# Differential attention and mLSTM branches, gated, merged, projected and normalised

A Trainium2 kernel in Tile, and a series of changes to it. Each change is traced through the code, then its result is given.

The kernel normalises and transposes x into split high and low halves `hh` and `hl`, then forms all projections as three-term matmuls from weights split the same way. Four mLSTM heads run chunk by chunk, and four attention heads follow through `score`, `combine`, `turn` and `weigh`. During attention, `weave` pulls steps of the generators in `fill` (gates, projections, `gate_z`) between the attention steps, and `pin` keeps every matmul and transpose in program order. Each head's gated output is stored to `y_d`, later split by `split_y`, and consumed by two `merge_pass` calls before the output projection. Buffers are tagged slots: most `tp` tags have one slot, "A", "B" and "I" have two, `raw` has two, and `wh`, `wl`, `acc` and `m` have three.

## The inputs

The reference program's inputs, by name, type and shape:

~~~text
x: float32 [1, 1024, 1024]
norm_pre: float32 [1, 1024]
norm_post: float32 [1, 1024]
w_in: float32 [1, 1024, 6664]
b_if: float32 [1, 8]
conv_qk: float32 [1, 4, 1024]
lambda_qk: float32 [1, 4, 64]
norm_a: float32 [1, 512]
norm_b: float32 [1, 512]
w_a: float32 [1, 512, 1024]
w_b: float32 [1, 512, 1024]
w_out: float32 [1, 1024, 1024]
~~~

## The kernel

This version passes the check below.

~~~python
import math
from contextlib import ExitStack
import concourse.bass as bass
import concourse.tile as tile
from concourse import mybir
from concourse._compat import with_exitstack
from concourse.masks import make_identity
F32 = mybir.dt.float32
F32R = mybir.dt.float32r
AF = mybir.ActivationFunctionType
ALU = mybir.AluOpType
PSUM = bass.MemoryType.PSUM
DRAM = bass.MemoryType.DRAM
P = 128
S = 1024
D = 1024
KT = D // P
NT = S // P
EPS = 1e-6
LAM_INIT = 0.8 - 0.6 * math.exp(-0.3 * 0)
NEG = -1.0e30
QA, KA, VA, ZA = 0, 512, 1024, 1536
QB, KB, VB, OB, ZB = 2048, 2560, 3072, 3584, 4096
GATES, GA, GB = 4608, 4616, 5640
NG = 8
CW = 264
WARM = 15
FB = 3
FW = (1.0, 0.6, 1.3, 1.0)
GB_AT = ((), (0, 1), (2, 3), (4, 5, 6, 7))
SUPPLY = (41.0, 51.0, 51.0, 51.0)
@with_exitstack
def kernel_body(
    ctx: ExitStack,
    tc: tile.TileContext,
    x: bass.AP,
    norm_pre: bass.AP,
    norm_post: bass.AP,
    w_in: bass.AP,
    b_if: bass.AP,
    conv_qk: bass.AP,
    lambda_qk: bass.AP,
    norm_a: bass.AP,
    norm_b: bass.AP,
    w_a: bass.AP,
    w_b: bass.AP,
    w_out: bass.AP,
    out: bass.AP,
):
    nc = tc.nc
    cp = ctx.enter_context(tc.tile_pool(name="cp", bufs=1))
    hp = ctx.enter_context(tc.tile_pool(name="hp", bufs=1))
    wp = ctx.enter_context(tc.tile_pool(name="wp", bufs=3))
    pp = ctx.enter_context(tc.tile_pool(name="pp", bufs=4))
    tp = ctx.enter_context(tc.tile_pool(name="tp", bufs=1))
    sp = ctx.enter_context(tc.tile_pool(name="sp", bufs=2))
    dp = ctx.enter_context(tc.tile_pool(name="dp", bufs=1, space=DRAM))
    ps_acc = ctx.enter_context(tc.tile_pool(name="ps_acc", bufs=3, space=PSUM))
    ps_s = ctx.enter_context(tc.tile_pool(name="ps_s", bufs=1, space=PSUM))
    ps_m = ctx.enter_context(tc.tile_pool(name="ps_m", bufs=3, space=PSUM))
    w_in_v = w_in[0].rearrange("(k p) n -> p k n", p=P)
    w_a_v = w_a[0].rearrange("(k p) n -> p k n", p=P)
    w_b_v = w_b[0].rearrange("(k p) n -> p k n", p=P)
    w_out_v = w_out[0].rearrange("(k p) n -> p k n", p=P)
    ordered = [False]
    def pin(ins):
        if ordered[0]:
            tc.keep_in_program_order(ins)
    def mm(*args, **kw):
        pin(nc.tensor.matmul(*args, **kw))
    def tr(**kw):
        pin(nc.tensor.transpose(**kw))
    def acc(name):
        return ps_acc.tile([P, 512], F32, tag="acc", name=name)
    def misc(name):
        return ps_m.tile([P, 512], F32, tag="m", name=name)
    def drain(gen):
        for _ in gen:
            pass
    def load_raw(name, shape, parts):
        raw = wp.tile(shape, F32, tag="raw", name=f"raw_{name}", bufs=2)
        for dst, src in parts:
            nc.sync.dma_start(dst(raw), src)
        return raw
    def split_raw(name, shape, raw, pool=None, tags=("wh", "wl"), bufs=3):
        pool = wp if pool is None else pool
        hi = pool.tile(shape, F32R, tag=tags[0], name=f"wh_{name}", bufs=bufs)
        lo = pool.tile(shape, F32R, tag=tags[1], name=f"wl_{name}", bufs=bufs)
        nc.scalar.copy(hi, raw)
        nc.vector.tensor_sub(lo, raw, hi.bitcast(F32))
        return hi, lo
    def load_split(name, shape, parts, **kw):
        return split_raw(name, shape, load_raw(name, shape, parts), **kw)
    def load_cols(name, view, c0, nk=KT):
        return load_split(
            name, [P, nk, P], [(lambda r: r, view[:, :, c0 : c0 + P])]
        )
    ident = cp.tile([P, P], F32, name="ident")
    make_identity(nc, ident)
    hh = hp.tile([P, KT, S], F32R, tag="hh", name="hh")
    hl = hp.tile([P, KT, S], F32R, tag="hl", name="hl")
    x_tags = ("I", "I", "J", "H")
    x_tiles = []
    def load_x(tt):
        xt = tp.tile([P, D], F32, tag=x_tags[tt % 4], name=f"x_{tt}",
                     bufs=2 if x_tags[tt % 4] == "I" else 1)
        for n0 in range(0, D, 512 if tt == 0 else D):
            n1 = n0 + (512 if tt == 0 else D)
            nc.sync.dma_start(xt[:, n0:n1], x[0, tt * P : (tt + 1) * P, n0:n1])
        x_tiles.append(xt)
    def half_parts(chunk, half):
        ks = slice(half * 4, half * 4 + 4)
        if chunk == 0:
            return CW, [
                (lambda r: r[:, :, 0:NG], w_in_v[:, ks, GATES : GATES + NG]),
                (lambda r: r[:, :, NG:CW], w_in_v[:, ks, VB : VB + 256]),
            ]
        c0 = {1: VB + 256, 2: OB, 3: OB + 256, 4: VA, 5: VA + 256}[chunk]
        return 256, [(lambda r: r, w_in_v[:, ks, c0 : c0 + 256])]
    def load_chunk(chunk, **kw):
        raws = []
        for half in range(2):
            n, parts = half_parts(chunk, half)
            raws.append(load_raw(f"c{chunk}_{half}", [P, 4, n], parts))
        def split():
            return n, [
                split_raw(f"c{chunk}_{half}", [P, 4, n], raws[half], **kw) for half in range(2)
            ]
        return split
    ones = cp.tile([P, P], F32, name="ones")
    nc.vector.memset(ones, 1.0)
    load_x(0)
    wst = cp.tile([P, 1], F32, name="wst")
    nc.scalar.activation(wst, ones[:, 0:1], AF.Square)
    pw = ps_s.tile([P, S], F32, tag="S", name="warm")
    for _ in range(WARM):
        nc.tensor.matmul(pw[:, 0:P], ones, ones, start=True, stop=True)
    npre = tp.tile([P, D], F32, tag="N", name="npre")
    nc.sync.dma_start(npre, norm_pre[0].partition_broadcast(P))
    chunk0 = load_chunk(0)
    load_x(1)
    chunk1 = load_chunk(1, pool=tp, tags=("A", "B"), bufs=2)
    scr = tp.tile([P, S], F32, tag="L", name="scr")
    lqk, lj, rows = scr[:, 0:256], scr[:, 256:320], scr[0:40, 320:448]
    uT, muT, gwT = scr[0:32, 448:576], scr[0:32, 576:832], scr[0:64, 832:960]
    nc.sync.dma_start(rows[0:32, :], conv_qk[0].rearrange("t (b p) -> (t b) p", p=P))
    nc.sync.dma_start(rows[32:36, :], norm_a[0].rearrange("(b p) -> b p", p=P))
    nc.sync.dma_start(rows[36:40, :], norm_b[0].rearrange("(b p) -> b p", p=P))
    bif = cp.tile([P, NG], F32, name="bif")
    nc.sync.dma_start(bif, b_if[0].partition_broadcast(P))
    nc.sync.dma_start(
        lqk, lambda_qk[0].rearrange("a b -> (a b)").partition_broadcast(P)
    )
    mhalf = cp.tile([P, 8], F32, name="mhalf")
    nc.gpsimd.memset(mhalf, -0.5)
    tri = cp.tile([P, P], F32, name="tri")
    nc.gpsimd.affine_select(
        out=tri, in_=ones, pattern=[[1, P]], compare_op=ALU.is_ge, fill=0.0,
        base=0, channel_multiplier=-1,
    )
    mask = cp.tile([P, P], F32, name="mask")
    nc.gpsimd.memset(mask, 0.0)
    nc.gpsimd.affine_select(
        out=mask, in_=mask, pattern=[[1, P]], compare_op=ALU.is_ge, fill=NEG,
        base=0, channel_multiplier=-1,
    )
    def norm_tile(tt):
        xt = x_tiles[tt]
        junk = tp.tile([P, D], F32, tag="K", name=f"xj_{tt}")
        st = sp.tile([P, 3], F32, tag="xst", name=f"xst_{tt}")
        parts = ((0, 512), (512, D)) if tt == 0 else ((0, D),)
        nc.scalar.activation(
            junk[:, : parts[0][1]], xt[:, : parts[0][1]], AF.Square, accum_out=st[:, 0:1]
        )
        if tt == 0:
            nc.vector.tensor_tensor_reduce(
                out=junk[:, 512:], in0=xt[:, 512:], in1=xt[:, 512:], scale=1.0, scalar=0.0,
                op0=ALU.mult, op1=ALU.add, accum_out=st[:, 1:2],
            )
            nc.vector.tensor_add(st[:, 0:1], st[:, 0:1], st[:, 1:2])
        nc.vector.tensor_scalar(st[:, 1:2], st[:, 0:1], 1.0 / D, EPS, ALU.mult, ALU.add)
        nc.gpsimd.tensor_tensor(st[:, 2:3], st[:, 1:2], mhalf[:, 0:1], ALU.pow)
        for n0, n1 in parts:
            nc.vector.scalar_tensor_tensor(
                out=xt[:, n0:n1], in0=xt[:, n0:n1], scalar=st[:, 2:3], in1=npre[:, n0:n1],
                op0=ALU.mult, op1=ALU.mult,
            )
        for half in range(2):
            pt = misc(f"xT_{tt}_{half}")
            for j in range(4):
                tr(
                    out=pt[:, j * P : (j + 1) * P],
                    in_=xt[:, (half * 4 + j) * P : (half * 4 + j + 1) * P],
                    identity=ident,
                )
            dst = (slice(None), slice(half * 4, half * 4 + 4), slice(tt * P, (tt + 1) * P))
            src = pt.rearrange("p (k t) -> p k t", k=4)
            nc.scalar.copy(hh[dst], src)
            nc.vector.tensor_sub(hl[dst], src, hh[dst].bitcast(F32))
    def tok_mm(chunk, tt):
        n, halves = chunk
        ps = acc("tok")
        ts_ = slice(tt * P, (tt + 1) * P)
        seq = [(half, k, i) for half in range(2) for k in range(4) for i in range(3)]
        if tt == 0:
            seq.sort(key=lambda e: (e[0], e[2], e[1]))
        for n_, (half, k, i) in enumerate(seq):
            a, b = ((hh, 0), (hl, 0), (hh, 1))[i]
            mm(
                ps[:, :n], a[:, half * 4 + k, ts_], halves[half][b][:, k, :],
                start=(n_ == 0), stop=(n_ == len(seq) - 1),
            )
            if n_ % 8 == 7:
                yield 0.85
        return ps
    gt = cp.tile([P, NG, NT], F32, name="gt")
    def big(name, shape, dtype=F32):
        return pp.tile(shape, dtype, tag="p", name=name)
    vb = [big(f"vb_{i}", [P, NT, 2, P + 1]) for i in range(2)]
    so = [big(f"so_{i}", [P, NT, 2, P + 1]) for i in range(2)]
    for i in range(2):
        nc.gpsimd.memset(vb[i][:, :, :, P : P + 1], 1.0)
        nc.gpsimd.memset(so[i][:, :, :, P : P + 1], 0.0)
    def tok_pass(ch, chunk, tt):
        ps = yield from tok_mm(chunk, tt)
        src = ps[:, 0:256].rearrange("p (h e) -> p h e", h=2)
        if ch == 0:
            nc.vector.tensor_add(gt[:, :, tt], ps[:, 0:NG], bif)
            nc.vector.tensor_copy(
                vb[0][:, tt, :, 0:P], ps[:, NG:CW].rearrange("p (h e) -> p h e", h=2)
            )
        elif ch == 1:
            nc.scalar.copy(vb[1][:, tt, :, 0:P], src)
        elif ch < 4:
            nc.scalar.activation(so[ch - 2][:, tt, :, 0:P], src, AF.Tanh, scale=0.5)
        else:
            nc.scalar.copy(va[ch - 4][:, tt], src)
    norm_tile(0)
    chunk0 = chunk0()
    for tt in range(NT):
        if tt + 2 < NT:
            load_x(tt + 2)
        if tt + 1 < NT:
            norm_tile(tt + 1)
        if tt == 0:
            chunk1 = chunk1()
        drain(tok_pass(0, chunk0, tt))
        drain(tok_pass(1, chunk1, tt))
    cols = cp.tile([P, 40], F32, name="cols")
    pc = misc("rowsT")
    tr(out=pc[:, 0:40], in_=rows, identity=ident[0:40, 0:40])
    nc.vector.tensor_scalar(cols[:, 0:32], pc[:, 0:32], 0.5, None, ALU.mult)
    nc.vector.tensor_scalar(cols[:, 32:36], pc[:, 32:36], 0.5 * (1.0 - LAM_INIT), None, ALU.mult)
    nc.vector.tensor_scalar(cols[:, 36:40], pc[:, 36:40], 0.5, None, ALU.mult)
    lam_s = cp.tile([P, 4], F32, name="lam_s")
    neglam = cp.tile([P, 1], F32, name="neglam")
    for i in range(2):
        nc.vector.tensor_tensor_reduce(
            out=lj, in0=lqk[:, i * 128 : i * 128 + 64], in1=lqk[:, i * 128 + 64 : i * 128 + 128],
            scale=1.0, scalar=0.0, op0=ALU.mult, op1=ALU.add, accum_out=lam_s[:, i : i + 1],
        )
    nc.scalar.activation(lam_s[:, 2:4], lam_s[:, 0:2], AF.Exp)
    nc.vector.tensor_sub(neglam, lam_s[:, 3:4], lam_s[:, 2:3])
    nc.vector.tensor_scalar(neglam, neglam, -LAM_INIT, None, ALU.add)
    ig = gt[:, 0:4, :].rearrange("p h c -> p (h c)")
    fg = gt[:, 4:8, :].rearrange("p h c -> p (h c)")
    def g32(name, n=32):
        return cp.tile([P, n], F32, name=name)
    ga_abs, ga_y, ga_w, ga_c, lf = (g32(f"gs{i}") for i in range(5))
    nc.vector.scalar_tensor_tensor(out=ga_abs, in0=fg, scalar=-1.0, in1=fg, op0=ALU.mult, op1=ALU.max)
    nc.scalar.activation(ga_y, ga_abs, AF.Exp, scale=-1.0)
    nc.vector.tensor_scalar(ga_w, ga_y, 1.0, None, ALU.add)
    nc.scalar.activation(lf, ga_w, AF.Ln)
    nc.vector.tensor_scalar(ga_c, ga_w, -1.0, None, ALU.add)
    nc.vector.tensor_sub(ga_c, ga_y, ga_c)
    nc.vector.tensor_add(lf, lf, ga_c)
    nc.vector.scalar_tensor_tensor(out=lf, in0=fg, scalar=0.0, in1=lf, op0=ALU.min, op1=ALU.subtract)
    pb = misc("gcum")
    mm(pb[:, 0:32], tri, lf, start=True, stop=True)
    mm(pb[:, 32:64], ones, lf, start=True, stop=True)
    bb = g32("bb", 64)
    nc.vector.tensor_copy(bb, pb[:, 0:64])
    b_c, bL = bb[:, 0:32], bb[:, 32:64]
    u_c = g32("u_c")
    nc.vector.tensor_sub(u_c, ig, b_c)
    pu = misc("uT")
    tr(out=pu[0:32, 0:P], in_=u_c, identity=ident)
    nc.vector.tensor_copy(uT, pu[0:32, 0:P])
    nc.vector.tensor_tensor_scan(
        out=muT[:, 0:P], data0=uT, data1=uT, initial=-3.0e38, op0=ALU.max, op1=ALU.max
    )
    nc.vector.tensor_copy(muT[:, P : 2 * P], muT[:, P - 1 : P].to_broadcast([32, P]))
    pm = misc("mu")
    tr(out=pm[:, 0:32], in_=muT[:, 0:P], identity=ident[0:32, 0:32])
    mm(pm[:, 32:64], muT[:, P : 2 * P], ident[0:32, 0:32], start=True, stop=True)
    mend, mprev, bLmu = g32("mend"), g32("mprev"), g32("bLmu")
    nc.vector.tensor_add(bLmu, bL, pm[:, 32:64])
    for h in range(4):
        hs = slice(h * 8, h * 8 + 8)
        nc.vector.tensor_tensor_scan(
            out=mend[:, hs], data0=bL[:, hs], data1=bLmu[:, hs], initial=0.0,
            op0=ALU.add, op1=ALU.max,
        )
    mend_v = mend.rearrange("p (h c) -> p h c", h=4)
    mprev_v = mprev.rearrange("p (h c) -> p h c", h=4)
    nc.vector.memset(mprev_v[:, :, 0:1], 0.0)
    nc.vector.tensor_copy(mprev_v[:, :, 1:8], mend_v[:, :, 0:7])
    gw = g32("gw", 64)
    gexp = g32("gexp", 96)
    g_c, wi_c = gw[:, 0:32], gw[:, 32:64]
    em_c, wk_c, dec_c = gexp[:, 0:32], gexp[:, 32:64], gexp[:, 64:96]
    nc.vector.tensor_tensor(g_c, mprev, pm[:, 0:32], ALU.max)
    nc.vector.tensor_sub(wi_c, mprev, g_c)
    nc.scalar.activation(wi_c, wi_c, AF.Exp)
    nc.vector.scalar_tensor_tensor(out=em_c, in0=b_c, scalar=-1.0, in1=g_c, op0=ALU.mult, op1=ALU.subtract)
    nc.vector.tensor_sub(dec_c, bL, mend)
    nc.vector.tensor_add(wk_c, u_c, dec_c)
    nc.vector.tensor_add(dec_c, dec_c, mprev)
    nc.scalar.activation(gexp, gexp, AF.Exp)
    nc.vector.tensor_scalar(wk_c, wk_c, P ** -0.5, None, ALU.mult)
    pg = misc("gwT")
    tr(out=pg[0:64, 0:P], in_=gw, identity=ident)
    nc.vector.tensor_copy(gwT, pg[0:64, 0:P])
    gw_d = dp.tile([64, P], F32, name="gw_d")
    nc.sync.dma_start(gw_d, gwT)
    def proj_half(wt, half):
        wh, wl = wt
        ps = acc("proj")
        ts_ = slice(half * 512, half * 512 + 512)
        for k in range(KT):
            for j, (a, b) in enumerate(((wh, hh), (wh, hl), (wl, hh))):
                mm(
                    ps, a[:, k, :], b[:, k, ts_],
                    start=(k == 0 and j == 0), stop=(k == KT - 1 and j == 2),
                )
            if k % 2:
                yield 1.28
        return ps
    y_d = dp.tile([8, P, S], F32, name="y_d")
    def proj_raw(name, col, tag, pad):
        wt = load_cols(name, w_in_v, col)
        dst = tp.tile([P, S + 4], F32, tag=tag, name=f"r_{name}", bufs=2)
        if pad:
            nc.gpsimd.memset(dst[:, 0:3], 0.0)
        o = 3 if pad else 0
        for half in range(2):
            ps = yield from proj_half(wt, half)
            nc.scalar.copy(dst[:, o + half * 512 : o + half * 512 + 512], ps)
        return dst
    def qk_proj(name, qc, kc, pad, res):
        res.append((yield from proj_raw(f"q{name}", qc, "A", pad)))
        res.append((yield from proj_raw(f"k{name}", kc, "B", pad)))
    def qk_proj_b(h, res):
        return qk_proj(f"b{h}", QB + h * P, KB + h * P, True, res)
    def qk_proj_a(h, res):
        return qk_proj(f"a{h}", QA + h * P, KA + h * P, False, res)
    def gate_z(col, head, slot):
        raw, rr, ncol, yt = head
        wt = load_cols(f"z{col}", w_in_v, col)
        ths = []
        for half in range(2):
            ps = yield from proj_half(wt, half)
            th = sp.tile([P, 512], F32, tag="zt", name="zt")
            nc.scalar.activation(th, ps, AF.Tanh, scale=0.5)
            nc.vector.scalar_tensor_tensor(
                out=th, in0=th, scalar=1.0, in1=ps, op0=ALU.add, op1=ALU.mult
            )
            ths.append(th)
            if half == 1:
                continue
            for hf in range(2):
                pt = misc("yT")
                for j in range(4):
                    tr(
                        out=pt[:, j * P : (j + 1) * P], in_=raw[:, hf * 4 + j], identity=ident
                    )
                nc.scalar.activation(
                    yt[:, hf * 512 : hf * 512 + 512], pt, AF.Copy, scale=ncol
                )
        for half in range(2):
            hs = slice(half * 512, half * 512 + 512)
            nc.gpsimd.tensor_mul(yt[:, hs], yt[:, hs], ths[half])
        nc.sync.dma_start(y_d[slot], yt)
    def mlstm_head(h, pads):
        qk = []
        for i, pad in enumerate(pads):
            blk = h + 4 * i
            cv = tp.tile([P, S], F32, tag="CD"[i], name=f"cv{i}_{h}")
            nc.vector.tensor_scalar(cv, pad[:, 0:S], cols[:, blk : blk + 1], None, ALU.mult)
            for t in range(1, 4):
                nc.vector.scalar_tensor_tensor(
                    out=cv, in0=pad[:, t : t + S], scalar=cols[:, t * 8 + blk : t * 8 + blk + 1],
                    in1=cv, op0=ALU.mult, op1=ALU.add,
                )
            th = tp.tile([P, S], F32, tag="E", name=f"th{i}_{h}")
            nc.scalar.activation(th, cv, AF.Tanh)
            nc.vector.scalar_tensor_tensor(
                out=cv, in0=th, scalar=1.0, in1=cv, op0=ALU.add, op1=ALU.mult
            )
            qk.append(cv)
        qc, kc = qk
        dt_ = tp.tile([P, NT, P], F32, tag="F", name=f"dt_{h}")
        nc.sync.dma_start(
            dt_.rearrange("p c t -> p (c t)"),
            gw_d[h * 8 : h * 8 + 8, :].rearrange("a b -> (a b)").partition_broadcast(P),
        )
        qi = tp.tile([P, S], F32, tag="G", name=f"qi_{h}")
        nc.sync.dma_start(
            qi, gw_d[32 + h * 8 : 40 + h * 8, :].rearrange("a b -> (a b)").partition_broadcast(P)
        )
        nc.vector.tensor_sub(dt_, mask.unsqueeze(1).to_broadcast([P, NT, P]), dt_)
        nc.gpsimd.tensor_mul(qi, qi, qc)
        raw = tp.tile([P, NT, P + 1], F32, tag="H", name=f"raw_{h}")
        stb = sp.tile([P, 4, NT], F32, tag="stb", name=f"stb_{h}")
        cn = None
        v_h, so_h = vb[h // 2], so[h // 2]
        for c in range(NT):
            hc = h * 8 + c
            cs = slice(c * P, (c + 1) * P)
            nc.scalar.activation(dt_[:, c], dt_[:, c], AF.Exp, bias=u_c[:, hc : hc + 1])
            pst = misc("sT")
            mm(pst[:, 0:P], kc[:, cs], qc[:, cs], start=True, stop=True)
            sm = sp.tile([P, P], F32, tag="sm", name="sm")
            nc.vector.scalar_tensor_tensor(
                out=sm, in0=pst[:, 0:P], scalar=P ** -0.5, in1=dt_[:, c], op0=ALU.mult, op1=ALU.mult
            )
            pn = misc("num")
            mm(pn[:, 0 : P + 1], sm, v_h[:, c, h % 2, :], start=True, stop=(c == 0))
            if c > 0:
                mm(pn[:, 0 : P + 1], qi[:, cs], cn, start=False, stop=True)
            nc.vector.scalar_tensor_tensor(
                out=raw[:, c], in0=so_h[:, c, h % 2, :], scalar=1.0, in1=pn[:, 0 : P + 1],
                op0=ALU.add, op1=ALU.mult,
            )
            junk = sp.tile([P, P], F32, tag="junk", name="junk")
            nc.scalar.activation(junk, raw[:, c, 0:P], AF.Square, accum_out=stb[:, 1, c : c + 1])
            if c < NT - 1:
                pk = misc("kT")
                tr(out=pk[:, 0:P], in_=kc[:, cs], identity=ident)
                kw = sp.tile([P, P], F32, tag="kw", name="kw")
                nc.scalar.activation(kw, pk[:, 0:P], AF.Copy, scale=wk_c[:, hc : hc + 1])
                pu_ = misc("upd")
                mm(pu_[:, 0 : P + 1], kw, v_h[:, c, h % 2, :], start=True, stop=True)
                cn_new = sp.tile([P, P + 1], F32, tag="cn", name="cn")
                if c == 0:
                    nc.vector.tensor_copy(cn_new, pu_[:, 0 : P + 1])
                else:
                    nc.vector.scalar_tensor_tensor(
                        out=cn_new, in0=cn, scalar=dec_c[:, hc : hc + 1], in1=pu_[:, 0 : P + 1],
                        op0=ALU.mult, op1=ALU.add,
                    )
                cn = cn_new
        hs = slice(h * 8, h * 8 + 8)
        den = raw[:, :, P]
        ss, dd, rr = (stb[:, i, :] for i in range(1, 4))
        nc.vector.scalar_tensor_tensor(
            out=dd, in0=den, scalar=-1.0, in1=em_c[:, hs], op0=ALU.mult, op1=ALU.max
        )
        nc.vector.tensor_tensor(dd, dd, den, ALU.max)
        nc.vector.scalar_tensor_tensor(
            out=dd, in0=dd, scalar=4.0 * EPS, in1=dd, op0=ALU.mult, op1=ALU.mult
        )
        nc.vector.scalar_tensor_tensor(
            out=ss, in0=ss, scalar=1.0 / P, in1=dd, op0=ALU.mult, op1=ALU.add
        )
        nc.gpsimd.tensor_tensor(rr, ss, mhalf, ALU.pow)
        yt = tp.tile([P, S], F32, tag="N", name=f"yb_{h}")
        return finish_head(raw[:, :, 0:P], rr, cols[:, 36 + h : 37 + h], yt)
    def finish_head(raw, rr, ncol, yt):
        for hf in range(2):
            cs = slice(hf * 4, hf * 4 + 4)
            nc.vector.tensor_mul(
                raw[:, cs], raw[:, cs], rr[:, cs].unsqueeze(2).to_broadcast([P, 4, P])
            )
        return raw, rr, ncol, yt
    def build_gm():
        gm = tp.tile([P, S], F32, tag="L", name="gm")
        nc.gpsimd.iota(gm, pattern=[[-1, S]], base=S - P, channel_multiplier=1,
                       allow_small_or_imprecise_dtypes=True)
        nc.gpsimd.tensor_scalar(gm, gm, -2.0, 0.0, ALU.mult, ALU.add)
        nc.gpsimd.affine_select(
            out=gm, in_=gm, pattern=[[-1, S]], compare_op=ALU.is_ge, fill=-1.0e32,
            base=S - P, channel_multiplier=1,
        )
        return gm
    h0, h1 = slice(0, 64), slice(64, 128)
    def stacks(h, qk):
        qs = [tp.tile([P, S], F32R, tag="CD"[c], name=f"qs{c}_{h}") for c in range(2)]
        khh = [tp.tile([P, S], F32R, tag="EF"[c], name=f"khh{c}_{h}") for c in range(2)]
        kll = [tp.tile([P, S], F32R, tag="GH"[c], name=f"kll{c}_{h}") for c in range(2)]
        tmp = tp.tile([P, S], F32R, tag="J", name=f"qtmp_{h}")
        q, k = (t[:, 0:S] for t in qk)
        nc.scalar.copy(qs[0][h0, :], q[h0, :])
        nc.scalar.copy(tmp[h1, :], q[h1, :])
        nc.vector.tensor_sub(tmp[h0, :], q[h0, :], qs[0][h0, :].bitcast(F32))
        nc.vector.tensor_sub(qs[1][h1, :], q[h1, :], tmp[h1, :].bitcast(F32))
        nc.sync.dma_start(qs[0][h1, :].bitcast(F32), tmp[h0, :].bitcast(F32))
        nc.sync.dma_start(qs[1][h0, :].bitcast(F32), tmp[h1, :].bitcast(F32))
        for c, hr in ((0, h0), (1, h1)):
            nc.scalar.copy(khh[c][hr, :], k[hr, :])
            nc.vector.tensor_sub(kll[c][hr, :], k[hr, :], khh[c][hr, :].bitcast(F32))
        for kk in (khh, kll):
            nc.sync.dma_start(kk[0][h1, :].bitcast(F32), kk[0][h0, :].bitcast(F32))
            nc.sync.dma_start(kk[1][h0, :].bitcast(F32), kk[1][h1, :].bitcast(F32))
        return qs, khh, kll
    def attn_head(h, stk, gm, after, res):
        if h > 0:
            nc.gpsimd.tensor_scalar(gm, gm, 0.25, 0.0, ALU.mult, ALU.add)
        qs, khh, kll = stk
        raw = tp.tile([P, NT, P], F32, tag="N", name=f"oa_{h}")
        sth = sp.tile([P, 5, NT], F32, tag="sth", name=f"sth_{h}")
        live = {}
        def score(i, c):
            nk = (i + 1) * P
            if c == 0:
                live[i] = [sp.tile([P, 4], F32, tag="ast", name="ast")]
            st = live[i][0]
            pss = ps_s.tile([P, S], F32, tag="S", name="S")
            for n0 in range(0, nk, 512):
                n1 = min(nk, n0 + 512)
                lhs = qs[c][:, i * P : (i + 1) * P]
                mm(pss[:, n0:n1], lhs, khh[c][:, n0:n1], start=True, stop=False)
                mm(pss[:, n0:n1], lhs, kll[c][:, n0:n1], start=False, stop=True)
            pr = tp.tile([P, S], F32, tag="IJ"[c], name=f"p{c}", bufs=2 - c)
            nm = st[:, c : c + 1]
            nc.vector.tensor_tensor_reduce(
                out=pr[:, :nk], in0=pss[:, :nk], in1=gm[:, (7 - i) * P : S],
                scale=-0.125, scalar=3.0e38, op0=ALU.add, op1=ALU.min, accum_out=nm,
            )
            nc.scalar.activation(
                pr[:, :nk], pr[:, :nk], AF.Exp, bias=nm, scale=-1.0,
                accum_out=sth[:, c, i : i + 1],
            )
            live[i].append(pr)
        def combine(i):
            nk = (i + 1) * P
            st, p0, p1 = live[i]
            nc.vector.reciprocal(st[:, 2:3], sth[:, 1, i : i + 1])
            nc.vector.scalar_tensor_tensor(
                out=st[:, 3:4], in0=sth[:, 0, i : i + 1], scalar=st[:, 2:3], in1=neglam,
                op0=ALU.mult, op1=ALU.mult,
            )
            nc.vector.scalar_tensor_tensor(
                out=p0[:, :nk], in0=p1[:, :nk], scalar=st[:, 3:4], in1=p0[:, :nk],
                op0=ALU.mult, op1=ALU.add,
            )
        def turn(i):
            p0 = live[i][1]
            pT = tp.tile([P, NT, P], F32, tag="K", name="pT")
            live[i] = pT
            for j0 in range(0, i + 1, 4):
                j1 = min(i + 1, j0 + 4)
                pt = misc("pT")
                for j in range(j0, j1):
                    tr(
                        out=pt[:, (j - j0) * P : (j - j0 + 1) * P],
                        in_=p0[:, j * P : (j + 1) * P], identity=ident,
                    )
                nc.scalar.copy(
                    pT[:, j0:j1], pt[:, 0 : (j1 - j0) * P].rearrange("p (j t) -> p j t", t=P)
                )
        def weigh(i):
            pT = live.pop(i)
            pv = misc("pv")
            for j in range(i + 1):
                mm(
                    pv[:, 0:P], pT[:, j], va[h // 2][:, j, h % 2, :], start=(j == 0), stop=(j == i)
                )
            nc.scalar.activation(raw[:, i], pv[:, 0:P], AF.Square, accum_out=sth[:, 2, i : i + 1])
            nc.scalar.copy(raw[:, i], pv[:, 0:P])
        for i in range(NT + 1):
            w = i + FB
            if i < NT:
                score(i, 0)
                yield w * FW[0]
                score(i, 1)
                combine(i)
                if i == NT - 1:
                    after()
                yield w * FW[1]
            if i > 0:
                turn(i - 1)
                yield w * FW[2]
                weigh(i - 1)
                yield w * FW[3]
        l0, ss, dd, rr = sth[:, 0, :], sth[:, 2, :], sth[:, 3, :], sth[:, 4, :]
        nc.vector.scalar_tensor_tensor(out=dd, in0=l0, scalar=EPS, in1=l0, op0=ALU.mult, op1=ALU.mult)
        nc.vector.scalar_tensor_tensor(
            out=ss, in0=ss, scalar=1.0 / P, in1=dd, op0=ALU.mult, op1=ALU.add
        )
        nc.gpsimd.tensor_tensor(rr, ss, mhalf, ALU.pow)
        res.append(
            finish_head(raw, rr, cols[:, 32 + h : 33 + h], raw.rearrange("p c t -> p (c t)"))
        )
    def run_tok(ch):
        chunk = load_chunk(ch)()
        if ch >= 4:
            va.append(big(f"va_{ch}", [P, NT, 2, P]))
        for tt in range(NT):
            yield from tok_pass(ch, chunk, tt)
    mr = {}
    gates = {}
    def gate(name, gcol, d, tg):
        wt = load_cols(f"{name}g{d}", w_in_v, gcol + d * P)
        for half in range(2):
            ps = yield from proj_half(wt, half)
            nc.scalar.activation(tg[:, half * 512 : half * 512 + 512], ps, AF.Tanh, scale=0.5)
        gates[name, d] = tg
    def gate_b(d):
        if d < 4:
            if d % 2 == 0:
                mr[d // 2] = big(f"m_{d // 2}", [P, 2, S])
            tg = mr[d // 2][:, d % 2, :]
        else:
            tg = tp.tile([P, S], F32, tag="AABB"[d - 4], name=f"gb_{d}", bufs=2)
        yield from gate("b", GB, d, tg)
    fill = []
    def pull(due):
        while due > 0 and fill:
            try:
                due -= next(fill[0])
            except StopIteration:
                fill.pop(0)
        return due
    def weave(chain, supply):
        total = sum((i + FB) * f for i in range(NT + 1) for n, f in enumerate(FW)
                    if (i < NT if n < 2 else i > 0))
        due = 0.0
        for want in chain:
            due = pull(due + want * supply / total)
    va = []
    nxt = []
    drain(qk_proj_b(0, nxt))
    drain(run_tok(2))
    for h in range(4):
        yt = mlstm_head(h, nxt)
        nxt = []
        drain(qk_proj_b(h + 1, nxt) if h < 3 else qk_proj_a(0, nxt))
        drain(gate_z(ZB + h * P, yt, 4 + h))
        if h == 0:
            drain(run_tok(3))
        if h == 2:
            drain(run_tok(4))
    gm = build_gm()
    ordered[0] = True
    stk = stacks(0, nxt)
    for h in range(4):
        yt, nxt = [], []
        if h < 3:
            qk_gen = qk_proj_a(h + 1, nxt)
            fill.append(qk_gen)
        if h == 0:
            fill.append(run_tok(5))
        else:
            fill += [gate_b(d) for d in GB_AT[h]]
        def after():
            nonlocal stk
            while qk_gen in fill:
                pull(0.01)
            if h < 3:
                stk = stacks(h + 1, nxt)
        weave(attn_head(h, stk, gm, after, yt), SUPPLY[h])
        fill.insert(0, gate_z(ZA + h * P, yt[0], h))
    while fill:
        pull(1.0)
    ordered[0] = False
    for i in (2, 3):
        mr[i] = big(f"m_{i}", [P, 2, S])
    def split_y(name, slot, tags):
        res = []
        for h in range(4):
            src = wp.tile([P, S], F32, tag="raw", name=f"{name}_{h}", bufs=2)
            nc.sync.dma_start(src, y_d[slot + h])
            y_hi = tp.tile([P, S], F32R, tag=tags[h], name=f"{name}h_{h}", bufs=tbufs[tags[h]])
            y_lo = tp.tile([P, S], F32R, tag=tags[4 + h], name=f"{name}l_{h}", bufs=tbufs[tags[4 + h]])
            nc.scalar.copy(y_hi, src)
            nc.vector.tensor_sub(y_lo, src, y_hi.bitcast(F32))
            res.append((y_hi, y_lo))
        return res
    tbufs = {t: (2 if t in "ABI" else 1) for t in "ABCDEFGHIJKLMN"}
    def merge_pass(name, w_v, slot, tags, first):
        wts = {}
        def gate_a(d):
            if d < 8 and not first:
                drain(gate("a", GA, d, tp.tile([P, S], F32, tag="CD"[d % 2], name="gat")))
        def merge(d):
            if d % 2 == 0:
                wts[d // 2] = load_split(
                    f"{name}w{d}", [P, 4, 256],
                    [(lambda r: r, w_v[:, :, d * P : d * P + 256])],
                )
            wh, wl = wts[d // 2]
            tg = gates.pop((name, d))
            md = mr[d // 2][:, d % 2, :]
            dc = slice((d % 2) * P, (d % 2) * P + P)
            for half in range(2):
                hs = slice(half * 512, half * 512 + 512)
                ps = acc("mrg")
                for kt in range(4):
                    y_hi, y_lo = ys[kt]
                    for j, (a, b) in enumerate(((wh, y_hi), (wh, y_lo), (wl, y_hi))):
                        mm(
                            ps, a[:, kt, dc], b[:, hs],
                            start=(kt == 0 and j == 0), stop=(kt == 3 and j == 2),
                        )
                nc.vector.scalar_tensor_tensor(
                    out=(md if first else tg)[:, hs], in0=tg[:, hs], scalar=1.0, in1=ps,
                    op0=ALU.add, op1=ALU.mult,
                )
                if not first:
                    nc.vector.tensor_add(md[:, hs], md[:, hs], tg[:, hs])
        gate_a(0)
        ys = split_y(f"y{name}", slot, tags)
        for d in range(8):
            gate_a(d + 1)
            merge(d)
    merge_pass("b", w_b_v, 4, "CDEFGHNK", True)
    merge_pass("a", w_a_v, 0, "AABBIIJL", False)
    mh = hp.tile([P, KT, S], F32R, tag="hh", name="mh")
    ml = hp.tile([P, KT, S], F32R, tag="hl", name="ml")
    for d in range(8):
        src = mr[d // 2][:, d % 2, :]
        nc.scalar.copy(mh[:, d], src)
        nc.vector.tensor_sub(ml[:, d], src, mh[:, d].bitcast(F32))
    npost = tp.tile([P, D], F32, tag="K", name="npost")
    nc.sync.dma_start(npost, norm_post[0].partition_broadcast(P))
    orow = [big(f"o_{i}", [P, 2, D]) for i in range(4)]
    ssq = cp.tile([P, NT, 4], F32, name="ssq")
    for cc in range(4):
        c0 = cc * 256
        halves = [
            load_split(
                f"o{cc}_{k}", [P, 4, 256],
                [(lambda r: r, w_out_v[:, k * 4 : k * 4 + 4, c0 : c0 + 256])],
            )
            for k in range(2)
        ]
        for tt in range(NT):
            ts_ = slice(tt * P, (tt + 1) * P)
            ps = acc("out")
            for kt in range(KT):
                wh, wl = halves[kt // 4]
                for i, (a, b) in enumerate(((mh, wh), (mh, wl), (ml, wh))):
                    mm(
                        ps[:, 0:256], a[:, kt, ts_], b[:, kt % 4, :],
                        start=(kt == 0 and i == 0), stop=(kt == KT - 1 and i == 2),
                    )
            junk = sp.tile([P, 512], F32, tag="zt", name="oj")
            nc.scalar.activation(
                junk[:, 0:256], ps[:, 0:256], AF.Square, scale=D ** -0.5,
                accum_out=ssq[:, tt, cc : cc + 1],
            )
            orr = orow[tt // 2][:, tt % 2, :]
            nc.vector.tensor_mul(orr[:, c0 : c0 + 256], ps[:, 0:256], npost[:, c0 : c0 + 256])
            if cc == 0:
                nc.gpsimd.tensor_scalar(
                    ssq[:, tt, 0:1], ssq[:, tt, 0:1], 1.0, 4.0 * EPS, ALU.mult, ALU.add
                )
            else:
                nc.gpsimd.tensor_add(ssq[:, tt, 0:1], ssq[:, tt, 0:1], ssq[:, tt, cc : cc + 1])
            if cc == 3:
                st = sp.tile([P, 3], F32, tag="ost", name="ost")
                nc.gpsimd.tensor_tensor(st[:, 2:3], ssq[:, tt, 0:1], mhalf[:, 0:1], ALU.pow)
                xr = tp.tile([P, D], F32, tag="EF"[tt % 2], name="xr")
                nc.sync.dma_start(xr, x[0, ts_, :])
                for n0 in range(0, D, 512):
                    ns = slice(n0, n0 + 512)
                    nc.vector.scalar_tensor_tensor(
                        out=orr[:, ns], in0=orr[:, ns], scalar=st[:, 2:3], in1=xr[:, ns],
                        op0=ALU.mult, op1=ALU.add,
                    )
                    nc.sync.dma_start(out[0, ts_, ns], orr[:, ns])
_INS = ["x", "norm_pre", "norm_post", "w_in", "b_if", "conv_qk", "lambda_qk",
        "norm_a", "norm_b", "w_a", "w_b", "w_out"]
_OUTS = [((1, S, D), "float32")]
def kernel(**inputs):
    import numpy as _np
    import concourse.bacc as _bacc
    import concourse.tile as _tile
    from concourse import mybir as _mybir
    from concourse.bass_utils import run_bass_kernel_spmd as _run
    nc = _bacc.Bacc("TRN2", target_bir_lowering=False, num_devices=1)
    arrays, args = {}, []
    for name in _INS:
        a = _np.ascontiguousarray(inputs[name])
        arrays[f"in_{name}_dram"] = a
        args.append(nc.dram_tensor(f"in_{name}_dram", a.shape, _mybir.dt.from_np(a.dtype), kind="ExternalInput").ap())
    for i, (shape, dtype) in enumerate(_OUTS):
        dt = _mybir.dt.from_np(_np.dtype(dtype))
        args.append(nc.dram_tensor(f"out_{i}_dram", shape, dt, kind="ExternalOutput").ap())
    with _tile.TileContext(nc) as tc:
        kernel_body(tc, *args)
    r = _run(nc, [arrays], core_ids=[0])
    return r.results[0]["out_0_dram"]
~~~

## The check

Each version is built for the chip and then run in the instruction-level simulator with its race detector on. The run must end, and the outputs must be finite and agree with the reference within bounds. A version can fail by a data race (a PSUM bank conflict among them), a semaphore race, a deadlock, NaN or inf, wrong values, a read of memory that it has not written, or a refusal by the build. The simulator fills memory that was never written with NaN and refuses most reads of bytes that still belong to an earlier tile. Tile gives a tile its slot at its first write; tiles of one tag take their slots in the order in which the code first writes them, while other ready work may be reordered; a deadlock over slots is found when the kernel is built.

## Change 1, to the kernel above

~~~diff
--- before.py
+++ after.py
@@ -25,7 +25,8 @@
 NG = 8
 CW = 264
 WARM = 15
-FB = 3
+FB = 5
+LAST = 14
 FW = (1.0, 0.6, 1.3, 1.0)
 GB_AT = ((), (0, 1), (2, 3), (4, 5, 6, 7))
 SUPPLY = (41.0, 51.0, 51.0, 51.0)
@@ -569,7 +570,7 @@
             nc.scalar.activation(raw[:, i], pv[:, 0:P], AF.Square, accum_out=sth[:, 2, i : i + 1])
             nc.scalar.copy(raw[:, i], pv[:, 0:P])
         for i in range(NT + 1):
-            w = i + FB
+            w = share(i)
             if i < NT:
                 score(i, 0)
                 yield w * FW[0]
@@ -615,6 +616,8 @@
             tg = tp.tile([P, S], F32, tag="AABB"[d - 4], name=f"gb_{d}", bufs=2)
         yield from gate("b", GB, d, tg)
     fill = []
+    def share(i):
+        return i + FB if i < NT else LAST
     def pull(due):
         while due > 0 and fill:
             try:
@@ -623,11 +626,24 @@
                 fill.pop(0)
         return due
     def weave(chain, supply):
-        total = sum((i + FB) * f for i in range(NT + 1) for n, f in enumerate(FW)
+        total = sum(share(i) * f for i in range(NT + 1) for n, f in enumerate(FW)
                     if (i < NT if n < 2 else i > 0))
         due = 0.0
         for want in chain:
             due = pull(due + want * supply / total)
+    tbufs = {t: (2 if t in "ABI" else 1) for t in "ABCDEFGHIJKLMN"}
+    def split_y(name, slot, tags):
+        res = []
+        for h in range(4):
+            src = wp.tile([P, S], F32, tag="raw", name=f"{name}_{h}", bufs=2)
+            nc.sync.dma_start(src, y_d[slot + h])
+            y_hi = tp.tile([P, S], F32R, tag=tags[h], name=f"{name}h_{h}", bufs=tbufs[tags[h]])
+            y_lo = tp.tile([P, S], F32R, tag=tags[4 + h], name=f"{name}l_{h}", bufs=tbufs[tags[4 + h]])
+            nc.scalar.copy(y_hi, src)
+            nc.vector.tensor_sub(y_lo, src, y_hi.bitcast(F32))
+            res.append((y_hi, y_lo))
+        return res
+    ys_b = []
     va = []
     nxt = []
     drain(qk_proj_b(0, nxt))
@@ -636,7 +652,11 @@
         yt = mlstm_head(h, nxt)
         nxt = []
         drain(qk_proj_b(h + 1, nxt) if h < 3 else qk_proj_a(0, nxt))
-        drain(gate_z(ZB + h * P, yt, 4 + h))
+        gz = gate_z(ZB + h * P, yt, 4 + h)
+        if h == 3:
+            fill.append(gz)
+        else:
+            drain(gz)
         if h == 0:
             drain(run_tok(3))
         if h == 2:
@@ -659,6 +679,8 @@
                 pull(0.01)
             if h < 3:
                 stk = stacks(h + 1, nxt)
+            else:
+                ys_b.extend(split_y("yb", 4, "CDEFGHLJ"))
         weave(attn_head(h, stk, gm, after, yt), SUPPLY[h])
         fill.insert(0, gate_z(ZA + h * P, yt[0], h))
     while fill:
~~~

The last mLSTM head's `gate_z` moves into `fill`, pacing comes from `share`, and an extra `split_y` of slots 4 to 7 runs in `after` at the last attention head. Two things are to be checked: whether `raw_3`'s reads in that `gate_z` come before `stacks(0, nxt)` needs tag "H" for `kll[1]`, and whether `yb_3` is first written in tag "N" before `oa_0`.

`raw_3` holds the one slot of "H". Its last reads are the eight transposes of `raw[:, hf * 4 + j]` in `gate_z`, which follow the first `proj_half`, four steps of 1.28. `stacks(0, nxt)` must write `kll[1]` into "H". `total` is 285.9, so the pull after `score(0, 0)` is 5 × 41 / 285.9 = 0.72, one step of `gate_z`. Then `score(0, 1)` issues a matmul reading `kll[1]`, and `pin` keeps it ahead of the transposes.

The circle closes. That matmul waits for `kll[1]`; `kll[1]` waits for "H", zero of one slot free; `raw_3` gives it up only after transposes that stand behind the matmul.

`yb_3` is first written by the Copy after those transposes. Wants before `weigh(0)` sum to 25.4, or 3.64 units: three steps. So `oa_0` claims "N" first and keeps it until the `ZA` `gate_z`, whose `zt` tiles queue behind the two waiting on `yb_3`. This second fault is met later, since `weigh(0)` stands behind the blocked `score(0, 1)`.

Verdict: it deadlocks.

Result: the version deadlocked.

~~~text
DeadlockException: Deadlock detected!
Tile wh_c5_0_3469 (needed by I-3471, InstTensorCopy from kernel.py::90) is waiting for a slot of tag 'wh' of pool 'wp' (bufs=3); all of that tag's slots are held by wh_ka1_3351, wh_qa1_3216, wh_z4480_3064.
Tile kll1_0_3037 (needed by I-3048, InstTensorTensor from kernel.py::502) is waiting for a slot of tag 'H' of pool 'tp' (bufs=1); all of that tag's slots are held by raw_3_2755.
Tile raw_z1536_3684 (needed by I-3685, InstDMACopy from kernel.py::84) is waiting for a slot of tag 'raw' of pool 'wp' (bufs=2); all of that tag's slots are held by raw_c5_0_3465, raw_c5_1_3467.
If the tiles on a line above must be live at the same time, raise bufs= for their tag or give some of them another tag.
  line 813, in kernel: with _tile.TileContext(nc) as tc:
~~~

## Change 2, to the kernel above

~~~diff
--- before.py
+++ after.py
@@ -25,7 +25,8 @@
 NG = 8
 CW = 264
 WARM = 15
-FB = 3
+FB = 5
+LAST = 14
 FW = (1.0, 0.6, 1.3, 1.0)
 GB_AT = ((), (0, 1), (2, 3), (4, 5, 6, 7))
 SUPPLY = (41.0, 51.0, 51.0, 51.0)
@@ -354,20 +355,10 @@
         return qk_proj(f"b{h}", QB + h * P, KB + h * P, True, res)
     def qk_proj_a(h, res):
         return qk_proj(f"a{h}", QA + h * P, KA + h * P, False, res)
-    def gate_z(col, head, slot):
+    def gate_z(col, head, slot, early=False):
         raw, rr, ncol, yt = head
         wt = load_cols(f"z{col}", w_in_v, col)
-        ths = []
-        for half in range(2):
-            ps = yield from proj_half(wt, half)
-            th = sp.tile([P, 512], F32, tag="zt", name="zt")
-            nc.scalar.activation(th, ps, AF.Tanh, scale=0.5)
-            nc.vector.scalar_tensor_tensor(
-                out=th, in0=th, scalar=1.0, in1=ps, op0=ALU.add, op1=ALU.mult
-            )
-            ths.append(th)
-            if half == 1:
-                continue
+        def flip():
             for hf in range(2):
                 pt = misc("yT")
                 for j in range(4):
@@ -377,6 +368,19 @@
                 nc.scalar.activation(
                     yt[:, hf * 512 : hf * 512 + 512], pt, AF.Copy, scale=ncol
                 )
+        if early:
+            flip()
+        ths = []
+        for half in range(2):
+            ps = yield from proj_half(wt, half)
+            th = sp.tile([P, 512], F32, tag="zt", name="zt")
+            nc.scalar.activation(th, ps, AF.Tanh, scale=0.5)
+            nc.vector.scalar_tensor_tensor(
+                out=th, in0=th, scalar=1.0, in1=ps, op0=ALU.add, op1=ALU.mult
+            )
+            ths.append(th)
+            if half == 0 and not early:
+                flip()
         for half in range(2):
             hs = slice(half * 512, half * 512 + 512)
             nc.gpsimd.tensor_mul(yt[:, hs], yt[:, hs], ths[half])
@@ -410,7 +414,7 @@
         )
         nc.vector.tensor_sub(dt_, mask.unsqueeze(1).to_broadcast([P, NT, P]), dt_)
         nc.gpsimd.tensor_mul(qi, qi, qc)
-        raw = tp.tile([P, NT, P + 1], F32, tag="H", name=f"raw_{h}")
+        raw = tp.tile([P, NT, P + 1], F32, tag="K", name=f"raw_{h}")
         stb = sp.tile([P, 4, NT], F32, tag="stb", name=f"stb_{h}")
         cn = None
         v_h, so_h = vb[h // 2], so[h // 2]
@@ -569,7 +573,7 @@
             nc.scalar.activation(raw[:, i], pv[:, 0:P], AF.Square, accum_out=sth[:, 2, i : i + 1])
             nc.scalar.copy(raw[:, i], pv[:, 0:P])
         for i in range(NT + 1):
-            w = i + FB
+            w = share(i)
             if i < NT:
                 score(i, 0)
                 yield w * FW[0]
@@ -615,6 +619,8 @@
             tg = tp.tile([P, S], F32, tag="AABB"[d - 4], name=f"gb_{d}", bufs=2)
         yield from gate("b", GB, d, tg)
     fill = []
+    def share(i):
+        return i + FB if i < NT else LAST
     def pull(due):
         while due > 0 and fill:
             try:
@@ -623,11 +629,24 @@
                 fill.pop(0)
         return due
     def weave(chain, supply):
-        total = sum((i + FB) * f for i in range(NT + 1) for n, f in enumerate(FW)
+        total = sum(share(i) * f for i in range(NT + 1) for n, f in enumerate(FW)
                     if (i < NT if n < 2 else i > 0))
         due = 0.0
         for want in chain:
             due = pull(due + want * supply / total)
+    tbufs = {t: (2 if t in "ABI" else 1) for t in "ABCDEFGHIJKLMN"}
+    def split_y(name, slot, tags):
+        res = []
+        for h in range(4):
+            src = wp.tile([P, S], F32, tag="raw", name=f"{name}_{h}", bufs=2)
+            nc.sync.dma_start(src, y_d[slot + h])
+            y_hi = tp.tile([P, S], F32R, tag=tags[h], name=f"{name}h_{h}", bufs=tbufs[tags[h]])
+            y_lo = tp.tile([P, S], F32R, tag=tags[4 + h], name=f"{name}l_{h}", bufs=tbufs[tags[4 + h]])
+            nc.scalar.copy(y_hi, src)
+            nc.vector.tensor_sub(y_lo, src, y_hi.bitcast(F32))
+            res.append((y_hi, y_lo))
+        return res
+    ys_b = []
     va = []
     nxt = []
     drain(qk_proj_b(0, nxt))
@@ -636,7 +655,11 @@
         yt = mlstm_head(h, nxt)
         nxt = []
         drain(qk_proj_b(h + 1, nxt) if h < 3 else qk_proj_a(0, nxt))
-        drain(gate_z(ZB + h * P, yt, 4 + h))
+        gz = gate_z(ZB + h * P, yt, 4 + h, early=h == 3)
+        if h == 3:
+            fill.append(gz)
+        else:
+            drain(gz)
         if h == 0:
             drain(run_tok(3))
         if h == 2:
@@ -659,6 +682,8 @@
                 pull(0.01)
             if h < 3:
                 stk = stacks(h + 1, nxt)
+            else:
+                ys_b.extend(split_y("yb", 4, "CDEFGHLJ"))
         weave(attn_head(h, stk, gm, after, yt), SUPPLY[h])
         fill.insert(0, gate_z(ZA + h * P, yt[0], h))
     while fill:
@@ -666,19 +691,7 @@
     ordered[0] = False
     for i in (2, 3):
         mr[i] = big(f"m_{i}", [P, 2, S])
-    def split_y(name, slot, tags):
-        res = []
-        for h in range(4):
-            src = wp.tile([P, S], F32, tag="raw", name=f"{name}_{h}", bufs=2)
-            nc.sync.dma_start(src, y_d[slot + h])
-            y_hi = tp.tile([P, S], F32R, tag=tags[h], name=f"{name}h_{h}", bufs=tbufs[tags[h]])
-            y_lo = tp.tile([P, S], F32R, tag=tags[4 + h], name=f"{name}l_{h}", bufs=tbufs[tags[4 + h]])
-            nc.scalar.copy(y_hi, src)
-            nc.vector.tensor_sub(y_lo, src, y_hi.bitcast(F32))
-            res.append((y_hi, y_lo))
-        return res
-    tbufs = {t: (2 if t in "ABI" else 1) for t in "ABCDEFGHIJKLMN"}
-    def merge_pass(name, w_v, slot, tags, first):
+    def merge_pass(name, w_v, ys, first):
         wts = {}
         def gate_a(d):
             if d < 8 and not first:
@@ -710,12 +723,11 @@
                 if not first:
                     nc.vector.tensor_add(md[:, hs], md[:, hs], tg[:, hs])
         gate_a(0)
-        ys = split_y(f"y{name}", slot, tags)
         for d in range(8):
             gate_a(d + 1)
             merge(d)
-    merge_pass("b", w_b_v, 4, "CDEFGHNK", True)
-    merge_pass("a", w_a_v, 0, "AABBIIJL", False)
+    merge_pass("b", w_b_v, ys_b, True)
+    merge_pass("a", w_a_v, split_y("ya", 0, "AABBIIKN"), False)
     mh = hp.tile([P, KT, S], F32R, tag="hh", name="mh")
     ml = hp.tile([P, KT, S], F32R, tag="hl", name="ml")
     for d in range(8):
~~~

The last mLSTM head's `gate_z` runs from `fill` with its transposes first, mLSTM `raw` moves to tag "K", and `ys_b` is split inside attention. Two things are to be checked: whether `flip` reads `raw_3` and first writes `yb_3` before `pT` and `oa_0` claim "K" and "N", and whether tags "CDEFGHLJ" have no reader still to come when `after` calls `split_y`.

`flip()` with `early` stands before the first yield, and `gz` is `fill[0]`. After `score(0, 0)` the due is 5 × 41 / 285.9 = 0.72, so the first `next` issues eight transposes of `raw_3` and the two writes of `yb_3`. `score(0, 0)` reads "C", "E" and "G", never "K". `turn(0)` and `weigh(0)` come later, so `pT` follows `raw_3` and `oa_0` follows `yb_3`.

`yb_3` is released when `gz` ends, after eight steps or 10.24. Wants through `score(3, 1)` sum to 71.5, or 10.25, so `gz` ends before `turn(2)`. Until then only `weigh(0)` and `weigh(1)` keep "m" slots waiting for "N", and the third serves `turn(1)`. At later heads the previous `gate_z` is `fill[0]` and ends after `weigh(1)`, at 58.7 × 51 / 285.9 = 10.47, so again no more than two "m" slots wait for "N".

`after` calls `split_y` at head 3 following `combine(7)`. "C" to "H" hold `qs`, `khh` and `kll`, last read by the matmuls of `score(7, 0)` and `score(7, 1)`; "L" holds `gm`, last read by their reduction; "J" holds `p1`, last read by `combine(7)`. All those readers are already issued.

Verdict: it passes the check.

Result: the version passed the check.

## Change 3, on top of change 2

~~~diff
--- before.py
+++ after.py
@@ -573,7 +573,7 @@
             nc.scalar.activation(raw[:, i], pv[:, 0:P], AF.Square, accum_out=sth[:, 2, i : i + 1])
             nc.scalar.copy(raw[:, i], pv[:, 0:P])
         for i in range(NT + 1):
-            w = share(i)
+            w = i + FB
             if i < NT:
                 score(i, 0)
                 yield w * FW[0]
~~~

The weight yielded by `attn_head` becomes `i + FB` at every step, while `weave` still computes `total` from `share`. Two things are to be checked: whether work that `weave` leaves in `fill` is still run before its results are read, and whether tiles sharing a tag are still first written in an order whose releases can all be reached.

`i + FB` and `share(i)` agree for i = 0 to 7; at i = 8 they give 13 and 14. Only the pulls after `turn(7)` and `weigh(7)` shrink, together by 2.3 × 51 / 285.9 = 0.41, or 0.33 at head 0. A step not taken stays in `fill`. `while qk_gen in fill:` finishes the projections before `stacks(h + 1, nxt)`. `run_tok(5)` is queued ahead of head 1's `qk_gen`, so `va[1]` exists for head 2. `while fill:` runs the rest before any gate or `ya` is read.

The tight orders lie at i of 3 or less, where the weights are equal. At head 0 the first pull runs `flip()` before `turn(0)`, and `gz` ends at 71.5 × 41 / 285.9 = 10.25, above its 10.24. At later heads the previous `gate_z` is `fill[0]` and ends after `weigh(1)`, at 58.7 × 51 / 285.9 = 10.47, with two of three "m" slots waiting on "N". A generator carried over holds up to two `wh` and one `acc`; `gate_z` adds one of each, within three.

Verdict: it passes the check.

Result: the version passed the check.

## Change 4, on top of change 2

~~~diff
--- before.py
+++ after.py
@@ -683,7 +683,7 @@
             if h < 3:
                 stk = stacks(h + 1, nxt)
             else:
-                ys_b.extend(split_y("yb", 4, "CDEFGHLJ"))
+                ys_b.extend(split_y("yb", 4, "CDEFGHLI"))
         weave(attn_head(h, stk, gm, after, yt), SUPPLY[h])
         fill.insert(0, gate_z(ZA + h * P, yt[0], h))
     while fill:
~~~

The low part of the fourth `yb` tile, `ybl_3`, takes a slot of tag "I" instead of tag "J". Two things are to be checked: whether `turn(6)` can release its `p0` in "I" without needing anything that waits behind `ybl_3`, and whether the "raw" slot that feeds `ybl_3` can stay held while weight loads pulled from `fill` proceed.

Tag "I" has two slots, and at i = 7 of head 3 the `p0` tiles of blocks 6 and 7 hold both, so `ybl_3` waits for the first. `turn(6)` is issued after `after()`. It reads a `p0` that `combine(6)` finished at i = 6, uses two "m" tiles, and fills a `pT` in "K" that `weigh(5)` left at i = 6. `ybl_3` is written by `nc.vector.tensor_sub`, and its matmul readers stand in `merge_pass` "b", behind `turn(6)`. The transposes therefore finish, the slot frees, and `ybl_3` takes it.

`raw` has two slots. The sources of `yb_0` to `yb_2` need only "C", "D", "E", "G", "H" and "L", all freed by `score(7, 0)` and `score(7, 1)`, so one source alone stays waiting. `load_cols` takes one `raw` tile, which the other slot supplies, and its ready split may pass the waiting subtraction. The projection steps pulled before `turn(6)` therefore go through.

Later, `yal_0` and `yal_1` ask for "I" only after `merge_pass` "b" has issued its reads of `ybl_3`.

Verdict: it passes the check.

Result: the version passed the check.

## Change 5, on top of change 2

~~~diff
--- before.py
+++ after.py
@@ -727,7 +727,7 @@
             gate_a(d + 1)
             merge(d)
     merge_pass("b", w_b_v, ys_b, True)
-    merge_pass("a", w_a_v, split_y("ya", 0, "AABBIIKN"), False)
+    merge_pass("a", w_a_v, split_y("ya", 0, "AABBIIJN"), False)
     mh = hp.tile([P, KT, S], F32R, tag="hh", name="mh")
     ml = hp.tile([P, KT, S], F32R, tag="hl", name="ml")
     for d in range(8):
~~~

The low part of the third `ya` tile, `yal_2`, takes tag "J" instead of tag "K". Two things are to be checked: whether every matmul that reads `ybl_3` in "J" is issued before `yal_2` is first written and can finish without it, and whether the "raw" slot held while `yal_2` waits is needed by no load in `merge_pass` "b".

`ybl_3` is the last letter of "CDEFGHLJ". Its readers are the matmuls of `merge_pass` "b" with kt = 3 and j = 1: eight values of `d` times two halves, 16 in all. `split_y("ya", 0, "AABBIIJN")` is an argument of the second `merge_pass` call, so it is evaluated after the first call has issued all 16. Those matmuls take weights, `ys_b` and `acc` slots, and their results are combined with gates issued by the end of `while fill:`; with `first` true, `gate_a` issues nothing. None of these inputs comes from `ya`, so the 16 finish and release "J" to `yal_2`.

The source of `yal_2` holds one of two `raw` slots while it waits. `merge_pass` "b" loads four weight tiles through `raw`, at d = 0, 2, 4 and 6, all written in the code before `ya_0`. Tiles of one tag are first written in that order, so all four have had their slot before `ya_2` takes one. The loads behind it are those of `ya_3`, of `merge_pass` "a" and of the output projection, none of which the 16 matmuls need.

Verdict: it passes the check.

Result: the version passed the check.

## Change 6, on top of change 5

~~~diff
--- before.py
+++ after.py
@@ -727,7 +727,7 @@
             gate_a(d + 1)
             merge(d)
     merge_pass("b", w_b_v, ys_b, True)
-    merge_pass("a", w_a_v, split_y("ya", 0, "AABBIIJN"), False)
+    merge_pass("a", w_a_v, split_y("ya", 0, "AABBIKJN"), False)
     mh = hp.tile([P, KT, S], F32R, tag="hh", name="mh")
     ml = hp.tile([P, KT, S], F32R, tag="hl", name="ml")
     for d in range(8):
~~~

The low part of the second `ya` tile, `yal_1`, takes tag "K" instead of the second slot of tag "I". Two things are to be checked: whether `npost`, the next tile of "K", is first written only after code whose matmuls finish reading `yal_1`, and whether the last `pT` in "K" has been read by `weigh(7)` before `yal_1` claims the slot.

`yal_1` is read by the matmuls of `merge_pass` "a" with kt = 1 and j = 1: eight values of `d` times two halves, 16 reads. `nc.sync.dma_start(npost, norm_post[0].partition_broadcast(P))` stands after that call and after the loop that fills `mh` and `ml`. `npost` is first read by `nc.vector.tensor_mul(orr[:, c0 : c0 + 256]` in the output loop, and the 16 matmuls take weights, `ya` tiles and `acc` slots, none of which depends on `npost`. So the load waits for "K", the matmuls finish without it, and the slot passes on.

The last `pT` is written by `turn(7)` at i = 8 of head 3, and `weigh(7)` reads it in eight matmuls. Both are issued inside `weave`, ahead of `while fill:`, of `merge_pass` "b" and of `split_y("ya", 0, "AABBIKJN")`. `weigh(7)` needs `va[1]`, which `run_tok(5)` filled before head 2, and one "m" slot; it waits on no `ya` tile. Its reads end, "K" is free, and `yal_1` takes the one slot, releasing its `raw` source.

Verdict: it passes the check.

Result: the version passed the check.
